# A change to a kernel

A Trainium2 kernel in raw Bass. Each change is traced through the code before it is run; then its result is given, and at the end why.

## The inputs

From the reference program:

~~~python
D_MODEL = 1024
BATCH = 1
SEQ = 128
DEPTH = 2
DEC_BATCH = 1
DEC_SEQ = 256
PAST_LEN = 128
GRID_W = 64
HEAD_DIM = 64
A_HEADS = 4
A_KV = 2
WINDOW = 128
B_HEADS = 4
B_KV = 2
Q_BLOCK = 128
ROPE_THETA = 10000.0
ROPE_QUARTER = HEAD_DIM // 4
SSM_HEADS = 8
SSM_HEAD_DIM = 64
D_SSM = SSM_HEADS * SSM_HEAD_DIM
SSM_GROUPS = 2
SSM_STATE = 64
CONV_W = 3
CHUNK = 128
XBC_DIM = D_SSM + 2 * SSM_GROUPS * SSM_STATE
D_MIX = A_HEADS * HEAD_DIM + B_HEADS * HEAD_DIM + D_SSM
IN_SIZES = (A_HEADS * HEAD_DIM, A_KV * HEAD_DIM, A_KV * HEAD_DIM,
            B_HEADS * HEAD_DIM, B_KV * HEAD_DIM, B_KV * HEAD_DIM,
            D_SSM, XBC_DIM, 2 * SSM_HEADS)
D_IN = (A_HEADS + 2 * A_KV + B_HEADS + 2 * B_KV) * HEAD_DIM + D_SSM + XBC_DIM + 2 * SSM_HEADS
N_EGROUPS = 4
EXPERTS_PER_GROUP = 4
N_EXPERTS = N_EGROUPS * EXPERTS_PER_GROUP
TOP_K_IN_GROUP = 2
D_EXPERT = 256
EPS = 1e-6
kernel_name = 'hymba_prefix_diffusion_step'
f32 = jnp.float32
~~~

The reference program's inputs, by name, type and shape:

~~~text
x_prompt: float32 [1, 128, 1024]
x_sample: float32 [1, 256, 1024]
cache_a_k: float32 [1, 2, 128, 2, 64]
cache_a_v: float32 [1, 2, 128, 2, 64]
cache_b_k: float32 [1, 2, 128, 2, 64]
cache_b_v: float32 [1, 2, 128, 2, 64]
state_ssm_fwd: float32 [1, 2, 8, 64, 64]
state_ssm_bwd: float32 [1, 2, 8, 64, 64]
c: float32 [1, 1024]
c_ctx: float32 [1024]
norm1_g: float32 [2, 1024]
norm2_g: float32 [2, 1024]
final_norm_g: float32 [1024]
w_ada: float32 [2, 1024, 6144]
b_ada: float32 [2, 6144]
w_in: float32 [2, 1024, 2320]
a_sink: float32 [2, 4]
q_norm_g: float32 [2, 64]
k_norm_g: float32 [2, 64]
conv_w: float32 [2, 3, 768]
conv_b: float32 [2, 768]
dt_bias: float32 [2, 2, 8]
a_log: float32 [2, 2, 8]
d_skip: float32 [2, 8]
ssm_norm_g: float32 [2, 512]
w_out: float32 [2, 1024, 1024]
w_router_group: float32 [2, 1024, 4]
b_router_group: float32 [2, 4]
w_router_expert: float32 [2, 1024, 16]
b_router_expert: float32 [2, 16]
w_gate: float32 [2, 16, 1024, 256]
w_up: float32 [2, 16, 1024, 256]
w_down: float32 [2, 16, 256, 1024]
~~~

## The kernel

This version passes the check below. Parts that the changes do not touch are left out, as marked.

~~~python
from contextlib import ExitStack
import numpy as np
import concourse.bass as bass
from concourse import mybir
from concourse.alu_op_type import AluOpType as ALU
ACT = mybir.ActivationFunctionType
F32 = mybir.dt.float32
F32R = mybir.dt.float32r
BF16 = mybir.dt.bfloat16
I32 = mybir.dt.int32
AX = mybir.AxisListType
P = 128
DEPTH, D, SEQ, DEC = 2, 1024, 128, 256
KD = D // P
TILES = (SEQ + DEC) // P
TOK = TILES * P
HD = 64
NH, NKV = 4, 2
SH, SG, DS = 8, 2, 512
XBC, DT = 768, 16
D_IN = 2320
OFF_B, OFF_Z, OFF_XBC, OFF_DT = 512, 1024, 1536, 2304
NG, EPG, FE = 4, 4, 256
NE = NG * EPG
EPS = 1e-6
SCALE = HD ** -0.5
BIG = 1e30
PIECE = 2048
RING = 8
WINDOW = 128
SH1, SC1, G1, SH2, SC2, G2 = (8 * i for i in range(6))
R_N1, R_N2, R_BADA, R_CW, R_CB, R_SG = 0, 8, 16, 64, 82, 88
N_PROW = 92
T_DTB, T_AL, T_DSK, T_SINK, T_BG, T_BE, T_GQK = 0, 16, 32, 40, 44, 48, 64
N_TAB = T_GQK + 6 * HD
names = ["ident", "incl_f", "incl_b", "after", "before", "ones", "iota"]
C_AT = {n: P * i for i, n in enumerate(names)}
C_MASK = P * len(names)
C_COS = C_MASK + 2 * DEC
C_SIN = C_COS + 2 * HD
N_CONST = C_SIN + 2 * HD
# ... lines 42 to 47 left out
    key = np.arange(DEC)[None, :]
# ... lines 49 to 60 left out
HEADS = [(m, t, h) for m in (1, 2, 0) for t in range(2) for h in range(NH)]
# ... lines 62 to 82 left out
def more_steps():
    return [s for p in range(1, TILES) for s in moe_steps(p)]
def layer_steps(l):
    ada = [("ada", l, t, k) for t in (1, 2) for k in range(KD)]
    ahead = [("ada", l + 1, 0, k) for k in range(KD)] if l + 1 < DEPTH else []
    s = [("norm", 0)] + ada[:3] + [("xbc",), ("rows", 0), ("ssm_in", 0), ("prep", 0), ("seg", 0), ("rows", 1), ("ssm_y", 0),
         ("ssm_in", 1), ("turn_qk", 0), ("seg", 1), ("prep", 1), ("rows_last",), ("ssm_y", 1), ("ssm_in", 2),
         ("turn_qk", 1), ("prep", 2), ("seg", 2), ("silu_z",)]
    s += [("ssm_y", 2), ("turn_qk", 2), ("ssm_off", 1), ("ssm_off", 2)]
    heads = head_steps()
    rest = ada[3:8] + [("ada_turn", l, 1)] + ada[8:14]
    done = 0
    for i, h in enumerate(heads):
        s.append(h)
        want = len(rest) * (i + 1) // len(heads)
        s += rest[done:want]
        done = want
    s += [("gate",)] + ada[14:] + [("turn_mix",), ("ada_turn", l, 2), ("wout",), ("norm", 1)] + ahead[:3]
    s += [("router",), ("hrow",)] + ahead[3:6] + [("rank",)] + ahead[6:]
    if ahead:
        s.append(("ada_turn", l + 1, 0))
    return s + moe_steps(0) + [("more",)]
def build(nc, a, a_out):
    PASSES = TILES
    pieces = [("ada", 0, 0, k) for k in range(KD)]
    more_pieces = []
    STEPS = [layer_steps(l) for l in range(DEPTH)]
# ... lines 110 to 133 left out
    with ExitStack() as ctx:
        def sb(name, shape, dt=F32, c=ctx):
            return c.enter_context(nc.sbuf_tensor(name, shape, dt))[:]
        all_sems = {}
        def sem(name):
            all_sems[name] = ctx.enter_context(nc.semaphore(name))
            return all_sems[name]
        def counter():
            n = [0]
            def more():
                n[0] += 1
                return n[0]
            return more
        xT = sb("xT", [P, KD, TOK])
        hT = sb("hT", [P, KD, TOK])
        ring = sb("ring", [P, RING, PIECE])
        const = sb("const", [P, N_CONST])
        pcol = sb("pcol", [P, 2 * N_PROW + 24])
        tab = sb("tab", [P, DEPTH, N_TAB])
        silu_c = sb("silu_c", [P, KD, 32])
        ada_rows = sb("ada_rows", [P, 512])
        prow = ada_rows[:, 0:3 * P].rearrange("p (i c) -> p i c", i=3)
# ... lines 156 to 160 left out
        mask_b = sb("mask_b", [P, 2, DEC], BF16)
        nsink = sb("nsink", [P, DEPTH, NH])
        a_exp = sb("a_exp", [P, DEPTH, DT])
        ctx_rows = sb("ctx_rows", [P, DEPTH, 4, NKV * HD])
        ckT = sb("ckT", [P, DEPTH, 2, P])
        h0 = hT.rearrange("p c t -> p (c t)")[:, 0:DEPTH * 512].rearrange("p (l d j g n) -> p l d j g n", l=DEPTH, d=2, j=2, g=2)
        h0T = sb("h0T", [P, DEPTH, 2, 2 * P])
        wr = sb("wr", [P, DEPTH, KD, NG + NE])
        small = sb("small", [P, 32])
        flag = sb("flag", [P, DEPTH], I32)
        def c_(name, n=P):
            return const[:, C_AT[name]:C_AT[name] + n]
        mix = ExitStack()
        with mix:
            row = sb("row", [P, TILES, 1024], c=mix)
            z = sb("z", [P, TILES, DS], c=mix)
            xbc = sb("xbc", [P, 6, TOK], c=mix)
            qkT = sb("qkT", [P, 6, TOK], c=mix)
            pT = sb("pT", [P, 3, 3 * P], c=mix)
            y = sb("y", [P, TILES, DS], c=mix)
            xs = sb("xs", [P, DS], c=mix)
            bro = sb("bro", [P, P], c=mix)
            gm = sb("gm", [P, 2, 2, P], c=mix)
            xd = sb("xd", [P, 2, SH, HD], c=mix)
# ... lines 185 to 216 left out
        psum = ctx.enter_context(nc.psum_tensor("psum", [P, 8, 512], F32))[:]
        bank_full = [sem(f"bank{b}_full") for b in range(8)]
        bank_read = [sem(f"bank{b}_read") for b in range(8)]
        ring_full = [sem(f"ring{b}_full") for b in range(RING)]
        pieces_used = sem("pieces_used")
        const_in, x_in, prow_in, tab_in, cache_in, wr_in = (sem(n) for n in (
            "const_in", "x_in", "prow_in", "tab_in", "cache_in", "wr_in"))
        dve_step, act_step, pool_step = (sem(n) for n in ("dve_step", "act_step", "pool_step"))
        out_sem = [sem(f"out{i}") for i in range(6)]
        y_out = sem("y_out")
        cols_ready, siluc_ready = sem("cols_ready"), sem("siluc_ready")
        setup_act, setup_dve = sem("setup_act"), sem("setup_dve")
        sig, per = {}, {}
        dve_steps, act_steps, pool_steps = counter(), counter(), counter()
# ... lines 231 to 249 left out
        def more(key):
            return key[0] in ("selT", "cwg", "xg", "gu", "hidT", "yg", "sc", "gate", "up", "down") and key[2] > 0
        def raised(name, l, p):
            return more_sig[l][name] if p else sig[name]
        def times(name, l, p, n):
            return (p - 1 if p else l) * per[name] + n
        def fill(key, b=None):
            if b is None:
                turn[0] = (turn[0] + 1) % 7
                b = turn[0]
            n_reads, n_fills = (more_reads[key[1]], more_fills[key[1]]) if more(key) else (reads, fills)
            before = n_reads[b]
            n_reads[b] += 1
            n_fills[b] += 1
            uses[key], read_at[key] = (b, n_fills[b]), n_reads[b]
            return read_sem(key), before
        def read_sem(key):
            return (more_read[key[1]] if more(key) else bank_read)[uses[key][0]]
        def full_sem(key):
            return (more_full[key[1]] if more(key) else bank_full)[uses[key][0]]
        def bank(key):
            return psum[:, uses[key][0], :]
        def filled(key):
            return full_sem(key), 1
        def full(key):
            return full_sem(key), uses[key][1]
        def was_read(key):
            return read_sem(key), 1
        def taken(key):
            return read_sem(key), read_at[key]
        def landed(key):
            n = piece_at[key]
            return (more_ring[key[1]] if more(key) else ring_full)[n % RING], 16 * (n // RING + 1)
        def slot(key):
            return ring[:, piece_at[key] % RING, :]
        def used(key):
            if more(key):
                release[key] = (more_used[key[1]], more_used_count[key[1]]())
            else:
                release[key] = (pieces_used, used_count())
            return release[key][0], 1
        def used_with(key, filling):
            release[key] = full(filling)
# ... lines 293 to 308 left out
        def _(pe):
            ident = c_("ident")
            def ada(l, t, k):
                key = ("ada", l, t)
                pe.wait_ge(*landed(("ada", l, t, k)))
                w = slot(("ada", l, t, k))
                if k == 0:
                    pe.wait_ge(*fill(key, 7))
                for q in range(4):
                    last = pe.matmul(psum[32 * q:32 * q + 32, 7, :], silu_c[:, k, :], w[:, q * 512:(q + 1) * 512],
                                     start=(k == 0), stop=(k == KD - 1), skip_group_check=True,
                                     tile_position=(0, 32 * q))
                if k == KD - 1:
                    last.then_inc(*filled(key))
                    used_with(("ada", l, t, k), key)
                else:
                    last.then_inc(*used(("ada", l, t, k)))
            def ada_turn(l, t):
                pe.wait_ge(*taken(("ada", l, t)))
                pe.wait_ge(*fill(("adaT", l, t), 7))
                for i in range(4):
                    last = pe.transpose(psum[:, 7, i * P:(i + 1) * P], ada_rows[:, i * P:(i + 1) * P], ident)
                last.then_inc(*filled(("adaT", l, t)))
            pe.wait_ge(const_in, 16)
            pe.wait_ge(x_in, 32)
            for c in range(KD):
                pe.wait_ge(*fill(("xin", c)))
                dst = bank(("xin", c))
                for m in range(TILES):
                    last = pe.transpose(dst[:, m * P:(m + 1) * P], row[:, m, c * P:(c + 1) * P], ident)
                last.then_inc(*filled(("xin", c)))
            pe.wait_ge(prow_in, 16 * (6 * DEPTH + 3))
            pe.wait_ge(*fill(("pcol",)))
            dst = bank(("pcol",))
            for i, n in enumerate((N_PROW, N_PROW, 24)):
                last = pe.transpose(dst[:, i * N_PROW:i * N_PROW + n], prow[0:n, i, :], ident[0:n, 0:n])
            last.then_inc(*filled(("pcol",)))
            pe.wait_ge(siluc_ready, 1)
            for k in range(KD):
                ada(0, 0, k)
            pe.wait_ge(cache_in, 16 * 12 * DEPTH)
            for l in range(DEPTH):
                pe.wait_ge(*fill(("ck", l)))
                dst = bank(("ck", l))
                for t in range(2):
                    last = pe.transpose(dst[:, t * P:(t + 1) * P], ctx_rows[:, l, t, :], ident)
                last.then_inc(*filled(("ck", l)))
                pe.wait_ge(*fill(("h0", l)))
                dst = bank(("h0", l))
                for d in range(2):
                    for j in range(2):
                        last = pe.transpose(dst[:, d * 256 + j * P:d * 256 + (j + 1) * P],
                                            h0[:, l, d, j, :, :].rearrange("p g n -> p (g n)"), ident)
                last.then_inc(*filled(("h0", l)))
            pe.wait_ge(setup_dve, 1)
            pe.wait_ge(wr_in, 16 * 2 * DEPTH)
            ada_turn(0, 0)
            def sums(key, l, n, base):
                pe.wait_ge(*fill(key))
                dst = bank(key)
                for c in range(KD):
                    if c % 2 == 0:
                        pe.wait_ge(sig["sq"], base + c // 2 + 1)
                    last = pe.matmul(dst[:, 0:TOK], c_("ones"), sq[:, c, :], start=(c == 0), stop=(c == KD - 1))
                last.then_inc(*filled(key))
            def moe(l, kind, arg):
                if kind == "select":
                    p = arg[0]
                    pe.wait_ge(raised("sel", l, p), times("sel", l, p, 1))
# ... lines 378 to 467 left out
            for l in range(DEPTH):
                for step in STEPS[l]:
                    kind, arg = step[0], step[1:]
                    if kind == "norm":
                        n = arg[0]
                        sums(("ss", l, n), l, n, (2 * l + n) * 4)
                    elif kind == "ada":
                        ada(*arg)
                    elif kind == "ada_turn":
                        ada_turn(*arg)
                    elif kind == "xbc":
                        for c in range(6):
                            pe.wait_ge(*fill(("xbc", l, c)))
                        dsts = [bank(("xbc", l, c)) for c in range(6)]
                        pe.wait_ge(*fill(("dt", l)))
                        dtd = bank(("dt", l))
                        for i in range(KD // 2):
                            pe.wait_ge(*landed(("xbc", l, i)))
                            w = slot(("xbc", l, i))[:, 0:2 * (XBC + DT)].rearrange("p (k n) -> p k n", k=2)
                            for kk in range(2):
# ... lines 488 to 695 left out
                        used_with(("wout", l, 3), ("wout", l, KD - 1))
                    elif kind == "router":
                        n = NG + NE
                        pe.wait_ge(*fill(("logitsT", l)))
                        dst = bank(("logitsT", l))
                        for k in range(KD):
                            pe.wait_ge(sig["h"], per["h"] * l + KD + k + 1)
# ... lines 703 to 754 left out
                    last.then_inc(*filled(("out", m, half)))
        @block.sync
        def _(sp):
            sp.dma_start(const, a["const"]).then_inc(const_in, 16)
            sp.dma_start(row[:, 0, :], a["x_prompt"][0]).then_inc(x_in, 16)
            sp.dma_start(row[:, 1:3, :], a["x_sample"][0].rearrange("(m p) d -> p m d", p=P)).then_inc(x_in, 16)
            def load(key, full_sem, n):
                dst = ring[:, n % RING, :]
                kind, l, at = key[0], key[1], key[2:]
                if kind == "ada":
                    t, k = at
                    src = a["w_ada"][l, k * P:(k + 1) * P, t * PIECE:(t + 1) * PIECE]
                elif kind == "xbc":
                    src = a["w_in"][l, 2 * at[0] * P:2 * (at[0] + 1) * P, OFF_XBC:D_IN].rearrange(
                        "(k p) n -> p k n", p=P)
                    dst = dst[:, 0:2 * (XBC + DT)].rearrange("p (k n) -> p k n", k=2)
                elif kind == "win":
                    src, dst = a["w_in"][l, at[0] * P:(at[0] + 1) * P, 0:OFF_XBC], dst[:, 0:OFF_XBC]
                elif kind == "wout":
                    src = a["w_out"][l, 2 * at[0] * P:2 * (at[0] + 1) * P, :].rearrange("(k p) n -> p k n", p=P)
                    dst = dst.rearrange("p (k n) -> p k n", k=2)
                elif kind == "down":
                    src = a["w_down"][l, at[1]].rearrange("(f p) n -> p f n", p=P)
                    dst = dst.rearrange("p (f n) -> p f n", f=2)
                else:
                    src = a["w_" + kind][l, at[1]].rearrange("(p t) f -> p (t f)", t=KD)
                sp.dma_start(dst, src).then_inc(full_sem, 16)
            for n, key in enumerate(pieces):
                if n >= RING:
                    sp.wait_ge(*release[pieces[n - RING]])
                load(key, ring_full[n % RING], n)
                l = key[1]
                if key != ("down", l, 0, NE - 1):
                    continue
                sp.wait_ge(sig["flag"], l + 1)
                over = sp.value_load(flag[0:1, l:l + 1], min_val=0, max_val=1)
                with sp.If(over != 0):
                    for former in pieces[n - RING + 1:n + 1]:
                        sp.wait_ge(*release[former])
                    for i, extra in enumerate(more_pieces):
                        if i >= RING:
                            sp.wait_ge(*release[(more_pieces[i - RING][0], l, *more_pieces[i - RING][1:])])
                        load((extra[0], l, *extra[1:]), more_ring[l][i % RING], i)
                    for extra in more_pieces[-RING:]:
                        sp.wait_ge(*release[(extra[0], l, *extra[1:])])
            for m in range(TILES):
                for half in range(2):
                    sp.wait_ge(*taken(("out", m, half)))
                dst = a_out[0][0] if m == 0 else a_out[1][0, (m - 1) * P:m * P, :]
                sp.dma_start(dst, row[:, m, :]).then_inc(y_out, 16)
            sp.wait_ge(y_out, 16 * TILES)
            for s in out_sem:
                sp.wait_ge(s, 16 * DEPTH)
        @block.scalar
        def _(act):
            for l in range(DEPTH):
                for name, r, n in (("norm1_g", R_N1, 8), ("norm2_g", R_N2, 8), ("b_ada", R_BADA, 48),
                                   ("conv_b", R_CB, 6), ("ssm_norm_g", R_SG, 4)):
                    act.dma_start(prow[r:r + n, l, :], a[name][l].rearrange("(r p) -> r p", p=P)).then_inc(prow_in, 16)
                act.dma_start(prow[R_CW:R_CW + 18, l, :],
                              a["conv_w"][l].rearrange("t (r p) -> (t r) p", p=P)).then_inc(prow_in, 16)
            for i, src in enumerate((a["final_norm_g"], a["c_ctx"], a["c"][0])):
                act.dma_start(prow[8 * i:8 * i + 8, 2, :], src.rearrange("(r p) -> r p", p=P)).then_inc(prow_in, 16)
            act.wait_ge(cols_ready, 1)
            act.activation(small[:, 0:16], pcol[:, 2 * N_PROW + 8:2 * N_PROW + 24], ACT.Exp, scale=-1.0)\
                .then_inc(setup_act, 1)
            for l in range(DEPTH):
                for name, at, n in (("dt_bias", T_DTB, 16), ("a_log", T_AL, 16), ("d_skip", T_DSK, 8),
                                    ("a_sink", T_SINK, 4), ("b_router_group", T_BG, 4), ("b_router_expert", T_BE, 16)):
                    src = a[name][l]
                    if len(src.shape) == 2:
                        src = src.rearrange("a b -> (a b)")
                    act.dma_start(tab[:, l, at:at + n], src.partition_broadcast(P)).then_inc(tab_in, 16)
                for name, at, n in (("q_norm_g", T_GQK, 4), ("k_norm_g", T_GQK + 4 * HD, 2)):
                    act.dma_start(tab[:, l, at:at + n * HD].rearrange("p (a b) -> p a b", a=n),
                                  a[name][l].unsqueeze(0).unsqueeze(0).to_broadcast((P, n, HD))).then_inc(tab_in, 16)
                for i, name in enumerate(("cache_a_k", "cache_b_k", "cache_a_v", "cache_b_v")):
                    act.dma_start(ctx_rows[:, l, i, :], a[name][0, l].rearrange("s k d -> s (k d)"))\
                        .then_inc(cache_in, 16)
                for d, name in enumerate(("state_ssm_fwd", "state_ssm_bwd")):
                    for j in range(2):
                        for g in range(2):
                            act.dma_start(h0[:, l, d, j, g, :],
                                          a[name][0, l, 4 * g + 2 * j:4 * g + 2 * j + 2].rearrange("h p n -> (h p) n"))\
                                .then_inc(cache_in, 16)
                act.dma_start(wr[:, l, :, 0:NG], a["w_router_group"][l].rearrange("(k p) n -> p k n", p=P))\
                    .then_inc(wr_in, 16)
                act.dma_start(wr[:, l, :, NG:], a["w_router_expert"][l].rearrange("(k p) n -> p k n", p=P))\
                    .then_inc(wr_in, 16)
            act.wait_ge(tab_in, 16 * 8 * DEPTH)
            act.activation(a_exp, tab[:, :, T_AL:T_AL + DT], ACT.Exp).then_inc(setup_act, 1)
            for l in range(DEPTH):
                act.wait_ge(*taken(("h0", l)))
            def ada(l, t):
                key = ("ada", l, t)
                act.wait_ge(*full(key))
                src = bank(key)
                act.copy(ada_rows, src).then_inc(*was_read(key))
            ada(0, 0)
            def norm(l, n):
                if n:
                    for s in out_sem:
                        act.wait_ge(s, 16 * (l + 1))
                for j in range(4):
                    for c in (2 * j, 2 * j + 1):
                        act.wait_ge(*taken(("xin", c) if not (l or n) else ("wout", l, c) if n else ("sc", l - 1, 0, c)))
                    ins = act.activation(sq[:, 2 * j:2 * j + 2, :], xT[:, 2 * j:2 * j + 2, :], ACT.Square)
                    ins.then_inc(sig["sq"], 1)
                key = ("ss", l, n)
                act.wait_ge(*full(key))
                src = bank(key)
                act.activation(src[:, 0:TOK], src[:, 0:TOK], ACT.Ln, bias=eps_col, scale=1.0 / D).then_inc(act_step, 1)
                act.wait_ge(act_step, act_steps())
                act.activation(src[:, 0:TOK], src[:, 0:TOK], ACT.Exp, scale=-0.5).then_inc(sig["rstd"], 1)
            act.wait_ge(setup_dve, 1)
            def moe(l, kind, arg):
                if kind == "select":
                    p = arg[0]
                    if p:
                        act.wait_ge(*full(("sc", l, p - 1, KD - 1)))
                    for g in range(NG):
                        key = ("selT", l, p, g)
                        act.wait_ge(*full(key))
                        src = bank(key)
                        act.copy(selT[:, g, :], src[:, 0:TOK]).then_inc(*was_read(key))
                elif kind == "gather":
                    p = arg[0]
                    for t in range(0, KD, 2):
                        gathered(act, act.copy, l, p, t)
                elif kind == "gu":
                    p, e = arg
                    act.wait_ge(*full(("gu", l, p, e)))
                    src = bank(("gu", l, p, e))
                    if e >= 2:
                        act.wait_ge(*taken(("gu", l, p, e - 2)))
                    act.activation(sg[:, e % 2, :], src[:, 0:FE], ACT.Silu).then_inc(raised("sgl", l, p), 1)
                elif kind == "turn_hid":
                    p, e = arg
                    key = ("hidT", l, p, e)
                    act.wait_ge(*full(key))
                    src = bank(key)
                    act.copy(hidT[:, e % 2, :], src[:, 0:2 * P]).then_inc(*was_read(key))
                elif kind == "down":
                    p, e = arg
                    if e % EPG == EPG - 1:
                        g = e // EPG
                        for half in range(2):
                            act.wait_ge(*full(("yg", l, p, g, half)))
                            src = bank(("yg", l, p, g, half))
                            act.copy(y_hi[:, g, half * 512:(half + 1) * 512], src).then_inc(raised("yhi", l, p), 1)
            for l in range(DEPTH):
                for step in STEPS[l]:
                    kind, arg = step[0], step[1:]
                    if kind == "norm":
                        norm(l, arg[0])
                    elif kind == "ada" and arg[2] == KD - 1:
                        ada(arg[0], arg[1])
                    elif kind == "xbc":
                        for c in range(6):
                            act.wait_ge(*taken(("xbc", l, c)))
                            act.activation(xbc[:, c, :], xbc[:, c, :], ACT.Silu).then_inc(sig["xbc_silu"], 1)
                        act.wait_ge(sig["dt_na"], per["dt_na"] * l + 1)
                        ins = act.activation(dtw[:, 1, :], dtw[:, 1, :], ACT.Exp)
# ... lines 918 to 1058 left out
        def _(dve):
# ... lines 1060 to 1062 left out
            dve.wait_ge(dve_step, dve_steps())
            dve.wait_ge(const_in, 16)
            dve.tensor_copy(ident_b, c_("ident"))
            dve.tensor_copy(mask_b, const[:, C_MASK:C_MASK + 2 * DEC].rearrange("p (b k) -> p b k", b=2))
            dve.memset(silu_c, 0.0).then_inc(dve_step, 1)
            dve.wait_ge(dve_step, dve_steps())
            for c in range(KD):
                key = ("xin", c)
                dve.wait_ge(*full(key))
                src = bank(key)
                dve.tensor_copy(xT[:, c, :], src[:, 0:TOK]).then_inc(*was_read(key))
            key = ("pcol",)
            dve.wait_ge(*full(key))
            src = bank(key)
            dve.tensor_copy(pcol, src[:, 0:2 * N_PROW + 24]).then_inc(*was_read(key))
            dve.wait_ge(*taken(key))
            dve.sem_inc(cols_ready, 1)
            dve.wait_ge(setup_act, 1)
            ts(small[:, 0:16], small[:, 0:16], 1.0, None, ALU.add).then_inc(dve_step, 1)
            dve.wait_ge(dve_step, dve_steps())
            dve.reciprocal(small[:, 16:32], small[:, 0:16]).then_inc(dve_step, 1)
            dve.wait_ge(dve_step, dve_steps())
            tt(silu_c[:, :, 0:2].rearrange("p k j -> p j k"), pcol[:, 2 * N_PROW + 8:2 * N_PROW + 24].rearrange("p (j k) -> p j k", j=2),
               small[:, 16:32].rearrange("p (j k) -> p j k", j=2), ALU.mult).then_inc(siluc_ready, 1)
            dve.wait_ge(tab_in, 16 * 8 * DEPTH)
            ts(nsink, tab[:, :, T_SINK:T_SINK + NH], -1.0, None, ALU.mult).then_inc(setup_dve, 1)
            for l in range(DEPTH):
                key = ("ck", l)
                dve.wait_ge(*full(key))
                src = bank(key)
                dve.tensor_copy(ckT[:, l, :, :].rearrange("p t s -> p (t s)"), src[:, 0:2 * P]).then_inc(*was_read(key))
                key = ("h0", l)
                dve.wait_ge(*full(key))
                src = bank(key)
                dve.tensor_copy(h0T[:, l, :, :].rearrange("p t s -> p (t s)"), src).then_inc(*was_read(key))
            def ada(l, t):
                key = ("adaT", l, t)
                dve.wait_ge(*full(key))
                src = bank(key).rearrange("p (i q j) -> p q i j", i=4, q=4)[:, :, :, 0:2]
                bias = pcol[:, l * N_PROW + R_BADA + 16 * t:l * N_PROW + R_BADA + 16 * (t + 1)]
                tt(mods[:, l, 16 * t:16 * (t + 1), :].rearrange("p (q i) j -> p q i j", q=4), src,
                   bias.rearrange("p (q i) -> p q i", q=4).unsqueeze(3).to_broadcast((P, 4, 4, 2)), ALU.add).then_inc(*was_read(key))
                dve.wait_ge(*taken(key))
                if t != 1:
                    n = t // 2
                    sc = (SC1, SC2)[n]
                    gain = pcol[:, l * N_PROW + (R_N1, R_N2)[n]:l * N_PROW + (R_N1, R_N2)[n] + KD]
                    stt(amul[:, l, n, :, :], mods[:, l, sc:sc + KD, :], 1.0,
                             gain.unsqueeze(2).to_broadcast((P, KD, 2)), ALU.add, ALU.mult).then_inc(dve_step, 1)
                    dve.wait_ge(dve_step, dve_steps())
            ada(0, 0)
            def norm(l, n):
                key = ("ss", l, n)
                dve.wait_ge(sig["rstd"], 2 * l + n + 1)
                dve.wait_ge(*full(key))
                src = bank(key)[:, 0:TOK].unsqueeze(1).to_broadcast((P, 4, TOK))
                for half in range(2):
                    ins = tt(hT[:, 4 * half:4 * half + 4, :], xT[:, 4 * half:4 * half + 4, :], src, ALU.mult)
                    if half:
                        ins.then_inc(*was_read(key))
                        dve.wait_ge(*taken(key))
                    else:
                        ins.then_inc(dve_step, 1)
                        dve.wait_ge(dve_step, dve_steps())
                    for c in range(4 * half, 4 * half + 4):
                        if l == DEPTH:
                            ts(hT[:, c, :], hT[:, c, :], pcol[:, 2 * N_PROW + c:2 * N_PROW + c + 1],
                                           None, ALU.mult).then_inc(sig["h"], 1)
                            continue
                        for j, part in ((0, slice(0, P)), (1, slice(P, TOK))):
                            ins = ts(hT[:, c, part], hT[:, c, part], amul[:, l, n, c, j:j + 1],
                                     mods[:, l, (SH1, SH2)[n] + c, j:j + 1], ALU.mult, ALU.add)
                        ins.then_inc(sig["h"], 1)
# ... lines 1136 to 1164 left out
            def moe(l, kind, arg):
                if kind == "select":
                    p = arg[0]
                    if p:
                        dve.wait_ge(*full(("xg", l, p - 1, KD - 1)))
                    for m in range(TILES):
                        for g in range(NG):
                            ins = ts(sel[:, m, g, :], c_("iota"), rt[:, 18 + p, m, g:g + 1], None, ALU.is_equal)
                    ins.then_inc(raised("sel", l, p), 1)
                    key = ("cwg", l, p)
                    dve.wait_ge(*full(key))
                    src = bank(key)
                    dve.tensor_copy(cwg.rearrange("p g j -> p (g j)"), src[:, 0:NE]).then_inc(*was_read(key))
                    dve.wait_ge(*taken(key))
                elif kind == "gather":
                    p = arg[0]
                    for t in range(1, KD, 2):
                        gathered(dve, dve.tensor_copy, l, p, t)
                elif kind == "gu":
                    p, e = arg
                    key = ("gu", l, p, e)
                    dve.wait_ge(raised("sgl", l, p), times("sgl", l, p, e + 1))
                    if e >= 2:
                        dve.wait_ge(*full(("hidT", l, p, e - 2)))
                    src = psum[:, uses[key][0], :]
                    stt(hid[:, e % 2, :], sg[:, e % 2, :], cwg[:, e // EPG, e % EPG:e % EPG + 1],
                                      src[:, FE:2 * FE], ALU.mult, ALU.mult).then_inc(*was_read(key))
                elif kind == "down":
                    p, e = arg
                    if e % EPG == EPG - 1:
                        g = e // EPG
                        for half in range(2):
                            key = ("yg", l, p, g, half)
                            part = slice(half * 512, (half + 1) * 512)
                            dve.wait_ge(raised("yhi", l, p), times("yhi", l, p, 2 * g + half + 1))
                            tt(y_lo[:, g, part], psum[:, uses[key][0], :],
                                             y_hi[:, g, part].bitcast(F32), ALU.subtract).then_inc(*was_read(key))
                elif kind == "scatter":
                    for c in range(KD):
                        residual(("sc", l, arg[0], c), c, l, G2)
            for l in range(DEPTH):
                for step in STEPS[l]:
# ... lines 1207 to 1209 left out
                    elif kind == "ada_turn":
                        ada(*arg)
                    elif kind == "xbc":
                        key = ("dt", l)
                        dve.wait_ge(*full(key))
                        src = bank(key)
                        bias = tab[:, l, T_DTB:T_DTB + DT].unsqueeze(1).to_broadcast((P, TILES, DT))
                        tt(dtw[:, 0, :].rearrange("p (m n) -> p m n", n=DT),
                                         src[:, 0:TILES * DT].rearrange("p (m n) -> p m n", n=DT), bias, ALU.add).then_inc(*was_read(key))
                        dve.wait_ge(*taken(key))
                        stt(dtw[:, 1, :], dtw[:, 0, :], -1.0, dtw[:, 0, :], ALU.mult, ALU.min).then_inc(sig["dt_na"], 1)
# ... lines 1221 to 1250 left out
                        if l == 0:
                            dve.wait_ge(setup_act, 2)
                        stt(dav, dts, -1.0, a_exp[:, l, :].unsqueeze(1).to_broadcast((P, TILES, DT)),
                                         ALU.mult, ALU.mult).then_inc(sig["da"], 1)
                    elif kind == "prep":
                        m = arg[0]
                        dve.wait_ge(*taken(("row", l, m, 0)))
                        dve.wait_ge(*taken(("row", l, m, 1)))
# ... lines 1259 to 1473 left out
        def _(pool):
            tt = pool.tensor_tensor
            pool.wait_ge(const_in, 16)
            pool.wait_ge(tab_in, 16 * 8 * DEPTH)
            for l in range(DEPTH):
                for step in STEPS[l]:
                    if step[0] != "ssm_in":
                        continue
                    m = step[1]
                    pool.wait_ge(sig["da"], per["da"] * l + 1)
                    if m:
                        pool.wait_ge(*full(("seg", l, m - 1, 1, 1)))
                    for d, tri in enumerate(("incl_f", "incl_b")):
                        ins = tt(ud[:, d, :, :], c_(tri).unsqueeze(1).to_broadcast((P, SH, P)),
                                 dav[:, m, 8 * d:8 * d + 8].unsqueeze(2).to_broadcast((P, SH, P)), ALU.mult)
                    ins.then_inc(sig["ud"], 1)
                    pool.wait_ge(*taken(("xs", l, m)))
                    pool.wait_ge(*taken(("cum", l, m)))
                    if m:
                        pool.wait_ge(*taken(("ydiag", l, m - 1)))
                    xh = xs.rearrange("p (h n) -> p h n", h=SH)
                    tt(yx.rearrange("p (h n) -> p h n", h=SH), xh,
                                    tab[:, l, T_DSK:T_DSK + SH].unsqueeze(2).to_broadcast((P, SH, HD)), ALU.mult).then_inc(sig["yx"], 1)
                    if m:
                        pool.wait_ge(*full(("state", l, m - 1)))
                    for d in range(2):
                        ins = tt(xd[:, d, :, :], xh,
                                 dts[:, m, 8 * d:8 * d + 8].unsqueeze(2).to_broadcast((P, SH, HD)), ALU.mult)
                    ins.then_inc(pool_step, 1)
                    pool.wait_ge(pool_step, pool_steps())
                    for d in range(2):
                        ins = tt(xdd[:, d, :, :], xd[:, d, :, :],
                                 ex[:, m, 16 + 8 * d:24 + 8 * d].unsqueeze(2).to_broadcast((P, SH, HD)), ALU.mult)
                    ins.then_inc(sig["xd"], 1)
_INS = ["x_prompt", "x_sample", "cache_a_k", "cache_a_v", "cache_b_k", "cache_b_v", "state_ssm_fwd",
# ... lines 1509 to 1511 left out
_OUTS = [(1, SEQ, D), (1, DEC, D)] + [(1, DEPTH, SEQ, NKV, HD)] * 4 + [(1, DEPTH, SH, HD, 64)] * 2
def kernel(**inputs):
# ... lines 1514 to 1518 left out
    a = {n: nc.dram_tensor("in_" + n, v.shape, F32, kind="ExternalInput").ap() for n, v in arrays.items()}
    outs = [nc.dram_tensor(f"out_{i}", s, F32, kind="ExternalOutput").ap() for i, s in enumerate(_OUTS)]
# ... lines 1521 to 1524 left out
~~~

## The check

Each version is built for the chip and then run in the instruction-level simulator with its race detector on. The run must end, and the outputs must be finite and agree with the reference within bounds. A version can fail by a data race, a semaphore race, a deadlock, NaN or inf, wrong values, a read of memory that it has not written, or a refusal by the build. The simulator fills memory that was never written with NaN and refuses most reads of bytes that still belong to an earlier tile.

## Change 1, to the kernel above

~~~diff
--- before.py
+++ after.py
@@ -85,7 +85,8 @@
 def layer_steps(l):
     ada = [("ada", l, t, k) for t in (1, 2) for k in range(KD)]
     ahead = [("ada", l + 1, 0, k) for k in range(KD)] if l + 1 < DEPTH else []
-    s = [("norm", 0)] + ada[:3] + [("xbc",), ("rows", 0), ("ssm_in", 0), ("prep", 0), ("seg", 0), ("rows", 1), ("ssm_y", 0),
+    s = [("norm", 0)] + ada[:3] + [("xbc",)] + ([("caches",)] if l == 0 else [])
+    s += [("rows", 0), ("ssm_in", 0), ("prep", 0), ("seg", 0), ("rows", 1), ("ssm_y", 0),
          ("ssm_in", 1), ("turn_qk", 0), ("seg", 1), ("prep", 1), ("rows_last",), ("ssm_y", 1), ("ssm_in", 2),
          ("turn_qk", 1), ("prep", 2), ("seg", 2), ("silu_z",)]
     s += [("ssm_y", 2), ("turn_qk", 2), ("ssm_off", 1), ("ssm_off", 2)]
@@ -163,7 +164,6 @@
         a_exp = sb("a_exp", [P, DEPTH, DT])
         ctx_rows = sb("ctx_rows", [P, DEPTH, 4, NKV * HD])
         ckT = sb("ckT", [P, DEPTH, 2, P])
-        h0 = hT.rearrange("p c t -> p (c t)")[:, 0:DEPTH * 512].rearrange("p (l d j g n) -> p l d j g n", l=DEPTH, d=2, j=2, g=2)
         h0T = sb("h0T", [P, DEPTH, 2, 2 * P])
         wr = sb("wr", [P, DEPTH, KD, NG + NE])
         small = sb("small", [P, 32])
@@ -178,6 +178,8 @@
             qkT = sb("qkT", [P, 6, TOK], c=mix)
             pT = sb("pT", [P, 3, 3 * P], c=mix)
             y = sb("y", [P, TILES, DS], c=mix)
+            h0 = y.rearrange("p m n -> p (m n)")[:, 0:DEPTH * 512].rearrange(
+                "p (l d j g n) -> p l d j g n", l=DEPTH, d=2, j=2, g=2)
             xs = sb("xs", [P, DS], c=mix)
             bro = sb("bro", [P, P], c=mix)
             gm = sb("gm", [P, 2, 2, P], c=mix)
@@ -219,8 +221,8 @@
         bank_read = [sem(f"bank{b}_read") for b in range(8)]
         ring_full = [sem(f"ring{b}_full") for b in range(RING)]
         pieces_used = sem("pieces_used")
-        const_in, x_in, prow_in, tab_in, cache_in, wr_in = (sem(n) for n in (
-            "const_in", "x_in", "prow_in", "tab_in", "cache_in", "wr_in"))
+        const_in, x_in, c_in, prow_in, tab_in, cache_in, wr_in = (sem(n) for n in (
+            "const_in", "x_in", "c_in", "prow_in", "tab_in", "cache_in", "wr_in"))
         dve_step, act_step, pool_step = (sem(n) for n in ("dve_step", "act_step", "pool_step"))
         out_sem = [sem(f"out{i}") for i in range(6)]
         y_out = sem("y_out")
@@ -337,32 +339,9 @@
                 for m in range(TILES):
                     last = pe.transpose(dst[:, m * P:(m + 1) * P], row[:, m, c * P:(c + 1) * P], ident)
                 last.then_inc(*filled(("xin", c)))
-            pe.wait_ge(prow_in, 16 * (6 * DEPTH + 3))
-            pe.wait_ge(*fill(("pcol",)))
-            dst = bank(("pcol",))
-            for i, n in enumerate((N_PROW, N_PROW, 24)):
-                last = pe.transpose(dst[:, i * N_PROW:i * N_PROW + n], prow[0:n, i, :], ident[0:n, 0:n])
-            last.then_inc(*filled(("pcol",)))
-            pe.wait_ge(siluc_ready, 1)
-            for k in range(KD):
-                ada(0, 0, k)
-            pe.wait_ge(cache_in, 16 * 12 * DEPTH)
-            for l in range(DEPTH):
-                pe.wait_ge(*fill(("ck", l)))
-                dst = bank(("ck", l))
-                for t in range(2):
-                    last = pe.transpose(dst[:, t * P:(t + 1) * P], ctx_rows[:, l, t, :], ident)
-                last.then_inc(*filled(("ck", l)))
-                pe.wait_ge(*fill(("h0", l)))
-                dst = bank(("h0", l))
-                for d in range(2):
-                    for j in range(2):
-                        last = pe.transpose(dst[:, d * 256 + j * P:d * 256 + (j + 1) * P],
-                                            h0[:, l, d, j, :, :].rearrange("p g n -> p (g n)"), ident)
-                last.then_inc(*filled(("h0", l)))
-            pe.wait_ge(setup_dve, 1)
-            pe.wait_ge(wr_in, 16 * 2 * DEPTH)
-            ada_turn(0, 0)
+            pe.wait_ge(c_in, 16 * 3)
+            pe.wait_ge(*fill(("ccol",)))
+            pe.transpose(bank(("ccol",))[:, 0:24], prow[0:24, 2, :], ident[0:24, 0:24]).then_inc(*filled(("ccol",)))
             def sums(key, l, n, base):
                 pe.wait_ge(*fill(key))
                 dst = bank(key)
@@ -371,6 +350,18 @@
                         pe.wait_ge(sig["sq"], base + c // 2 + 1)
                     last = pe.matmul(dst[:, 0:TOK], c_("ones"), sq[:, c, :], start=(c == 0), stop=(c == KD - 1))
                 last.then_inc(*filled(key))
+            pe.wait_ge(setup_dve, 1)
+            sums(("ss", 0, 0), 0, 0, 0)
+            pe.wait_ge(siluc_ready, 1)
+            pe.wait_ge(prow_in, 16 * 6 * DEPTH)
+            pe.wait_ge(*fill(("pcol",)))
+            dst = bank(("pcol",))
+            for i in range(DEPTH):
+                last = pe.transpose(dst[:, i * N_PROW:(i + 1) * N_PROW], prow[0:N_PROW, i, :], ident[0:N_PROW, 0:N_PROW])
+            last.then_inc(*filled(("pcol",)))
+            for k in range(KD):
+                ada(0, 0, k)
+            ada_turn(0, 0)
             def moe(l, kind, arg):
                 if kind == "select":
                     p = arg[0]
@@ -470,7 +461,23 @@
                     kind, arg = step[0], step[1:]
                     if kind == "norm":
                         n = arg[0]
-                        sums(("ss", l, n), l, n, (2 * l + n) * 4)
+                        if l or n:
+                            sums(("ss", l, n), l, n, (2 * l + n) * 4)
+                    elif kind == "caches":
+                        pe.wait_ge(cache_in, 16 * 12 * DEPTH)
+                        for lc in range(DEPTH):
+                            pe.wait_ge(*fill(("ck", lc)))
+                            dst = bank(("ck", lc))
+                            for t in range(2):
+                                last = pe.transpose(dst[:, t * P:(t + 1) * P], ctx_rows[:, lc, t, :], ident)
+                            last.then_inc(*filled(("ck", lc)))
+                            pe.wait_ge(*fill(("h0", lc)))
+                            dst = bank(("h0", lc))
+                            for d in range(2):
+                                for j in range(2):
+                                    last = pe.transpose(dst[:, d * 256 + j * P:d * 256 + (j + 1) * P],
+                                                        h0[:, lc, d, j, :, :].rearrange("p g n -> p (g n)"), ident)
+                            last.then_inc(*filled(("h0", lc)))
                     elif kind == "ada":
                         ada(*arg)
                     elif kind == "ada_turn":
@@ -696,6 +703,7 @@
                         used_with(("wout", l, 3), ("wout", l, KD - 1))
                     elif kind == "router":
                         n = NG + NE
+                        pe.wait_ge(wr_in, 16 * 2 * DEPTH)
                         pe.wait_ge(*fill(("logitsT", l)))
                         dst = bank(("logitsT", l))
                         for k in range(KD):
@@ -755,9 +763,35 @@
                     last.then_inc(*filled(("out", m, half)))
         @block.sync
         def _(sp):
+            for i, src in enumerate((a["final_norm_g"], a["c_ctx"], a["c"][0])):
+                sp.dma_start(prow[8 * i:8 * i + 8, 2, :], src.rearrange("(r p) -> r p", p=P)).then_inc(c_in, 16)
             sp.dma_start(const, a["const"]).then_inc(const_in, 16)
             sp.dma_start(row[:, 0, :], a["x_prompt"][0]).then_inc(x_in, 16)
             sp.dma_start(row[:, 1:3, :], a["x_sample"][0].rearrange("(m p) d -> p m d", p=P)).then_inc(x_in, 16)
+            def small_parameters():
+                for l in range(DEPTH):
+                    for name, at, n in (("dt_bias", T_DTB, 16), ("a_log", T_AL, 16), ("d_skip", T_DSK, 8),
+                                        ("a_sink", T_SINK, 4), ("b_router_group", T_BG, 4), ("b_router_expert", T_BE, 16)):
+                        src = a[name][l]
+                        if len(src.shape) == 2:
+                            src = src.rearrange("a b -> (a b)")
+                        sp.dma_start(tab[:, l, at:at + n], src.partition_broadcast(P)).then_inc(tab_in, 16)
+                    for name, at, n in (("q_norm_g", T_GQK, 4), ("k_norm_g", T_GQK + 4 * HD, 2)):
+                        sp.dma_start(tab[:, l, at:at + n * HD].rearrange("p (a b) -> p a b", a=n),
+                                      a[name][l].unsqueeze(0).unsqueeze(0).to_broadcast((P, n, HD))).then_inc(tab_in, 16)
+                    for i, name in enumerate(("cache_a_k", "cache_b_k", "cache_a_v", "cache_b_v")):
+                        sp.dma_start(ctx_rows[:, l, i, :], a[name][0, l].rearrange("s k d -> s (k d)"))\
+                            .then_inc(cache_in, 16)
+                    for d, name in enumerate(("state_ssm_fwd", "state_ssm_bwd")):
+                        for j in range(2):
+                            for g in range(2):
+                                sp.dma_start(h0[:, l, d, j, g, :],
+                                              a[name][0, l, 4 * g + 2 * j:4 * g + 2 * j + 2].rearrange("h p n -> (h p) n"))\
+                                    .then_inc(cache_in, 16)
+                    sp.dma_start(wr[:, l, :, 0:NG], a["w_router_group"][l].rearrange("(k p) n -> p k n", p=P))\
+                        .then_inc(wr_in, 16)
+                    sp.dma_start(wr[:, l, :, NG:], a["w_router_expert"][l].rearrange("(k p) n -> p k n", p=P))\
+                        .then_inc(wr_in, 16)
             def load(key, full_sem, n):
                 dst = ring[:, n % RING, :]
                 kind, l, at = key[0], key[1], key[2:]
@@ -780,6 +814,8 @@
                     src = a["w_" + kind][l, at[1]].rearrange("(p t) f -> p (t f)", t=KD)
                 sp.dma_start(dst, src).then_inc(full_sem, 16)
             for n, key in enumerate(pieces):
+                if n == RING:
+                    small_parameters()
                 if n >= RING:
                     sp.wait_ge(*release[pieces[n - RING]])
                 load(key, ring_full[n % RING], n)
@@ -813,45 +849,17 @@
                     act.dma_start(prow[r:r + n, l, :], a[name][l].rearrange("(r p) -> r p", p=P)).then_inc(prow_in, 16)
                 act.dma_start(prow[R_CW:R_CW + 18, l, :],
                               a["conv_w"][l].rearrange("t (r p) -> (t r) p", p=P)).then_inc(prow_in, 16)
-            for i, src in enumerate((a["final_norm_g"], a["c_ctx"], a["c"][0])):
-                act.dma_start(prow[8 * i:8 * i + 8, 2, :], src.rearrange("(r p) -> r p", p=P)).then_inc(prow_in, 16)
             act.wait_ge(cols_ready, 1)
             act.activation(small[:, 0:16], pcol[:, 2 * N_PROW + 8:2 * N_PROW + 24], ACT.Exp, scale=-1.0)\
                 .then_inc(setup_act, 1)
-            for l in range(DEPTH):
-                for name, at, n in (("dt_bias", T_DTB, 16), ("a_log", T_AL, 16), ("d_skip", T_DSK, 8),
-                                    ("a_sink", T_SINK, 4), ("b_router_group", T_BG, 4), ("b_router_expert", T_BE, 16)):
-                    src = a[name][l]
-                    if len(src.shape) == 2:
-                        src = src.rearrange("a b -> (a b)")
-                    act.dma_start(tab[:, l, at:at + n], src.partition_broadcast(P)).then_inc(tab_in, 16)
-                for name, at, n in (("q_norm_g", T_GQK, 4), ("k_norm_g", T_GQK + 4 * HD, 2)):
-                    act.dma_start(tab[:, l, at:at + n * HD].rearrange("p (a b) -> p a b", a=n),
-                                  a[name][l].unsqueeze(0).unsqueeze(0).to_broadcast((P, n, HD))).then_inc(tab_in, 16)
-                for i, name in enumerate(("cache_a_k", "cache_b_k", "cache_a_v", "cache_b_v")):
-                    act.dma_start(ctx_rows[:, l, i, :], a[name][0, l].rearrange("s k d -> s (k d)"))\
-                        .then_inc(cache_in, 16)
-                for d, name in enumerate(("state_ssm_fwd", "state_ssm_bwd")):
-                    for j in range(2):
-                        for g in range(2):
-                            act.dma_start(h0[:, l, d, j, g, :],
-                                          a[name][0, l, 4 * g + 2 * j:4 * g + 2 * j + 2].rearrange("h p n -> (h p) n"))\
-                                .then_inc(cache_in, 16)
-                act.dma_start(wr[:, l, :, 0:NG], a["w_router_group"][l].rearrange("(k p) n -> p k n", p=P))\
-                    .then_inc(wr_in, 16)
-                act.dma_start(wr[:, l, :, NG:], a["w_router_expert"][l].rearrange("(k p) n -> p k n", p=P))\
-                    .then_inc(wr_in, 16)
-            act.wait_ge(tab_in, 16 * 8 * DEPTH)
-            act.activation(a_exp, tab[:, :, T_AL:T_AL + DT], ACT.Exp).then_inc(setup_act, 1)
-            for l in range(DEPTH):
-                act.wait_ge(*taken(("h0", l)))
             def ada(l, t):
                 key = ("ada", l, t)
                 act.wait_ge(*full(key))
                 src = bank(key)
                 act.copy(ada_rows, src).then_inc(*was_read(key))
-            ada(0, 0)
             def norm(l, n):
+                if not (l or n):
+                    act.wait_ge(*taken(("xin", KD - 1)))
                 if n:
                     for s in out_sem:
                         act.wait_ge(s, 16 * (l + 1))
@@ -907,9 +915,14 @@
                     kind, arg = step[0], step[1:]
                     if kind == "norm":
                         norm(l, arg[0])
+                        if not (l or arg[0]):
+                            ada(0, 0)
                     elif kind == "ada" and arg[2] == KD - 1:
                         ada(arg[0], arg[1])
                     elif kind == "xbc":
+                        if l == 0:
+                            act.wait_ge(tab_in, 16 * 8 * DEPTH)
+                            act.activation(a_exp, tab[:, :, T_AL:T_AL + DT], ACT.Exp).then_inc(setup_act, 1)
                         for c in range(6):
                             act.wait_ge(*taken(("xbc", l, c)))
                             act.activation(xbc[:, c, :], xbc[:, c, :], ACT.Silu).then_inc(sig["xbc_silu"], 1)
@@ -1063,7 +1076,8 @@
             dve.wait_ge(dve_step, dve_steps())
             dve.wait_ge(const_in, 16)
             dve.tensor_copy(ident_b, c_("ident"))
-            dve.tensor_copy(mask_b, const[:, C_MASK:C_MASK + 2 * DEC].rearrange("p (b k) -> p b k", b=2))
+            dve.tensor_copy(mask_b, const[:, C_MASK:C_MASK + 2 * DEC].rearrange("p (b k) -> p b k", b=2))\
+                .then_inc(setup_dve, 1)
             dve.memset(silu_c, 0.0).then_inc(dve_step, 1)
             dve.wait_ge(dve_step, dve_steps())
             for c in range(KD):
@@ -1071,10 +1085,10 @@
                 dve.wait_ge(*full(key))
                 src = bank(key)
                 dve.tensor_copy(xT[:, c, :], src[:, 0:TOK]).then_inc(*was_read(key))
-            key = ("pcol",)
+            key = ("ccol",)
             dve.wait_ge(*full(key))
             src = bank(key)
-            dve.tensor_copy(pcol, src[:, 0:2 * N_PROW + 24]).then_inc(*was_read(key))
+            dve.tensor_copy(pcol[:, 2 * N_PROW:2 * N_PROW + 24], src[:, 0:24]).then_inc(*was_read(key))
             dve.wait_ge(*taken(key))
             dve.sem_inc(cols_ready, 1)
             dve.wait_ge(setup_act, 1)
@@ -1084,17 +1098,11 @@
             dve.wait_ge(dve_step, dve_steps())
             tt(silu_c[:, :, 0:2].rearrange("p k j -> p j k"), pcol[:, 2 * N_PROW + 8:2 * N_PROW + 24].rearrange("p (j k) -> p j k", j=2),
                small[:, 16:32].rearrange("p (j k) -> p j k", j=2), ALU.mult).then_inc(siluc_ready, 1)
-            dve.wait_ge(tab_in, 16 * 8 * DEPTH)
-            ts(nsink, tab[:, :, T_SINK:T_SINK + NH], -1.0, None, ALU.mult).then_inc(setup_dve, 1)
-            for l in range(DEPTH):
-                key = ("ck", l)
-                dve.wait_ge(*full(key))
-                src = bank(key)
-                dve.tensor_copy(ckT[:, l, :, :].rearrange("p t s -> p (t s)"), src[:, 0:2 * P]).then_inc(*was_read(key))
-                key = ("h0", l)
-                dve.wait_ge(*full(key))
-                src = bank(key)
-                dve.tensor_copy(h0T[:, l, :, :].rearrange("p t s -> p (t s)"), src).then_inc(*was_read(key))
+            key = ("pcol",)
+            dve.wait_ge(*full(key))
+            src = bank(key)
+            dve.tensor_copy(pcol[:, 0:2 * N_PROW], src[:, 0:2 * N_PROW]).then_inc(*was_read(key))
+            dve.wait_ge(*taken(key))
             def ada(l, t):
                 key = ("adaT", l, t)
                 dve.wait_ge(*full(key))
@@ -1210,6 +1218,10 @@
                     elif kind == "ada_turn":
                         ada(*arg)
                     elif kind == "xbc":
+                        if l == 0:
+                            dve.wait_ge(tab_in, 16 * 8 * DEPTH)
+                            ts(nsink, tab[:, :, T_SINK:T_SINK + NH], -1.0, None, ALU.mult).then_inc(dve_step, 1)
+                            dve.wait_ge(dve_step, dve_steps())
                         key = ("dt", l)
                         dve.wait_ge(*full(key))
                         src = bank(key)
@@ -1252,6 +1264,17 @@
                             dve.wait_ge(setup_act, 2)
                         stt(dav, dts, -1.0, a_exp[:, l, :].unsqueeze(1).to_broadcast((P, TILES, DT)),
                                          ALU.mult, ALU.mult).then_inc(sig["da"], 1)
+                    elif kind == "caches":
+                        for lc in range(DEPTH):
+                            key = ("ck", lc)
+                            dve.wait_ge(*full(key))
+                            src = bank(key)
+                            dve.tensor_copy(ckT[:, lc, :, :].rearrange("p t s -> p (t s)"), src[:, 0:2 * P])\
+                                .then_inc(*was_read(key))
+                            key = ("h0", lc)
+                            dve.wait_ge(*full(key))
+                            src = bank(key)
+                            dve.tensor_copy(h0T[:, lc, :, :].rearrange("p t s -> p (t s)"), src).then_inc(*was_read(key))
                     elif kind == "prep":
                         m = arg[0]
                         dve.wait_ge(*taken(("row", l, m, 0)))
~~~

### Trace

1. Hunks in order.
- `layer_steps`: `("caches",)` enters layer 0 after `("xbc",)`.
- Buffers: `h0` moves from a view of `hT` to a view of `y`.
- Semaphores: `c_in` is new.
- PE setup: `ccol` transpose, then `sums(("ss", 0, 0), ...)`, then `pcol`, `ada`, `ada_turn`. Cache transposes move to "caches", and the `wr_in` wait moves to "router".
- SP: three `c_in` DMAs come first; `small_parameters()` runs at `n == RING`.
- ACT: parameter DMAs leave; `a_exp` moves to "xbc"; `ada(0, 0)` follows norm 0; the `h0` waits go; a `("xin", KD - 1)` wait comes in.
- DVE: `setup_dve` now rides on `mask_b`; `pcol` is filled in two parts; `nsink` moves to "xbc"; `ckT`/`h0T` copies move to "caches".

2. `pcol` in two parts. The c rows come from three SP DMAs, and PE waits `c_in, 16 * 3`, the full 48. The layer rows come from 6 ACT DMAs per layer, and PE waits `prow_in, 16 * 6 * DEPTH` = 192, also the full count. Rows 0-8, 8-16, 16-64, 64-82, 82-88 and 88-92 cover `N_PROW` = 92, so `prow[0:N_PROW, i, :]` holds no unwritten row. DVE puts 24 columns at 184..207 from `ccol` and 184 columns at 0..183 from `pcol`. ACT reads 192..207 after `cols_ready`, disjoint from the later copy. All 208 columns are written under the offsets that later code reads.

3. Is `prow` overwritten too early, being `ada_rows[:, 0:3 * P]`? ACT's `act.copy(ada_rows, src)` waits for `full(("ada", 0, 0))`, raised by the last matmul of `ada(0, 0, 7)`. Both prow transposes precede it on PE, and the Trainium skill states that MATMULs (a transpose being one) start and complete in program order. The DMAs were already waited on before those transposes. No overlap.

4. Banks. Printed code rotates over seven banks; taking the start as 0, the eight `xin` fills take 1,2,3,4,5,6,0,1, `ccol` takes 2, `ss` 3, `pcol` 4. `xbc` takes 5,6,0,1,2,3 and `dt` 4. `ck0`, `h0_0`, `ck1`, `h0_1` take 5,6,0,1. Every fill has one reader increment: `ccol` and `pcol` by DVE copies, `ss` by the second half of DVE's norm, the caches by DVE copies. `fill` counts in PE program order and the waits use these counts, whatever the starting turn. `ada` and `adaT` remain on bank 7, alternating ACT and DVE reads. No new bank shares two unserialised users.

5. Is there a cycle in the new setup? PE does `xin`, `ccol`, waits `setup_dve`, then `sums`. DVE raises `setup_dve` before its `xin` copies, copies all eight, copies `ccol`, raises `cols_ready`, waits `setup_act` 1. ACT gives that Exp, waits `setup_dve`, enters norm 0, and writes four Square groups (`sq` reaches 4). PE waits 1,2,3,4 at c = 0,2,4,6 and finishes `ss`. ACT then does Ln, Exp, `rstd`, and waits for `ada`. DVE meanwhile raises `siluc_ready` without needing `ss`, then waits for `pcol`. PE takes `siluc_ready`, transposes `pcol`, runs eight ada pieces, and waits for ACT's copy in `ada_turn`. ACT reaches that copy because `norm` comes first. DVE then takes `adaT` and finally norm 0. The chain has no back edge. PE skips the repeated sum through `if l or n`.

6. SP. The first eight pieces are exactly the `("ada", 0, 0, k)` pieces, loaded without a wait. At n = 8 `small_parameters()` issues all DMAs before `release[pieces[0]]` is waited on, so nothing that PE needs hides behind a ring release. Counts: `tab_in` 8 per layer, wait 256; `cache_in` 4 + 8 per layer, wait 384; `wr_in` 2 per layer, wait 64. Each wait is for the whole count, so no partial mix of DMA completions can meet it.

7. Removed ACT waits on `taken(("h0", l))`. What did they protect? `sq`'s declaration is left out, so its storage is not shown. The printed new wait `act.wait_ge(*taken(("xin", KD - 1)))` precedes the first Square, and it implies that all PE reads of `row` completed. If `sq` shares `row`, that closes the early-write hazard; if it shares `hT`, the cache states no longer live there. A sharing with `y` would collide with the new `h0`, and no printed line suggests it: `sq` must hold 8 × 384 elements, against `y`'s 3 × 512 floats.

8. `h0` in `y`. It needs 1024 columns and `y` has 1536. DMAs write it freely early on; PE waits `cache_in` before reading. The first y results belong to `ssm_y`, after "caches" in every engine's step order. DVE passes `full(("h0", lc))` for both layers before leaving its branch, so its later writes of `y` are ordered. An ACT or Pool write driven by a bank that PE fills after "caches" is ordered by PE's completion order. Before "caches" no printed line touches `y`; the exact `y` writers are left out.

9. `setup_dve` now means less. It formerly followed `nsink`; now it follows `mask_b`, with `ident_b` and the waited-on opening DVE lines before it. `nsink` is written in "xbc" and completed by `dve.wait_ge(dve_step, dve_steps())`; only after that does DVE raise `dt_na`, which ACT waits for in the same step. An ACT read of `nsink` in the heads is therefore ordered. The extra `dve_step` increment is paired with its own `dve_steps()` call, so the counts stay exact.

10. `a_exp`: ACT waits `tab_in` 256, then raises `setup_act` to 2; DVE waits `setup_act, 2` before `dav`. ACT needs nothing from DVE's later work to reach that point. Pool keeps its own `tab_in` wait. `wr` is read in "router" behind the new PE wait.

11. Does "caches" stall? PE's fills wait for `xbc` reads, which DVE does in its preceding step. DVE copies in the same order ck0, h0_0, ck1, h0_1. Nothing in DVE's printed "xbc" lines needs a PE fill made after "caches". ACT shows no caches branch; the middle of its dispatch is left out, as is the code that builds `pieces` from `STEPS`.

12. Are `ckT` and `h0T` complete before PE reads them? The attention heads and `ssm_off` come after many more fills; banks 5,6,0,1 are filled again, and each fill waits for the copy's read increment. `ssm_y` also rests on DVE's later `prep`. An earlier `h0T` reader in unseen lines is the residual doubt.

13. Operands: DMAs go from DRAM to SBUF, the transposes are fp32 into PSUM, and DVE reads one PSUM input per copy. One semaphore is added and no buffer grows. A pass is forecast. The riskiest new access is `h0` inside `y`, closed by the "caches" position ahead of `ssm_y` together with `full(("h0", lc))`; the remaining doubt lies in unseen aliases of `sq` and `y`.

Verdict before the run: it passes the check (chance of passing: 80 in 100).

### Result

The version passed the check.

## Why change 1 passed

A near version failed with a data race:

~~~text
RaceCondition: Single-core race (core 0)
WRITE(ada_rows) without proper synchronization with prior op READ(ada_rows) which is PE instruction #66, but this WRITE is only synchronized with PE instructions through #65.
Prior Instruction I-147 :  PE Matmult wait:S[bank4_read]>=1 out=[dt.float32@psum_set+2048:[[4096, 128], [1, 92]]] in=[dt.float32@const_set:[[1664, 92], [1, 92]], dt.float32@ada_rows_set:[[512, 92], [1, 128]]] start_tensor_calc=True stop_tensor_calc=True is_transpose=True tile_size=(128, 128) tile_position=(0, 0) 
[cut]
~~~

From that version to this one (the hunks that bear on the fault; 3 others are left out):

~~~diff
--- before.py
+++ after.py
@@ -354,6 +354,4 @@
             sums(("ss", 0, 0), 0, 0, 0)
             pe.wait_ge(siluc_ready, 1)
-            for k in range(KD):
-                ada(0, 0, k)
             pe.wait_ge(prow_in, 16 * 6 * DEPTH)
             pe.wait_ge(*fill(("pcol",)))
@@ -362,4 +360,6 @@
                 last = pe.transpose(dst[:, i * N_PROW:(i + 1) * N_PROW], prow[0:N_PROW, i, :], ident[0:N_PROW, 0:N_PROW])
             last.then_inc(*filled(("pcol",)))
+            for k in range(KD):
+                ada(0, 0, k)
             ada_turn(0, 0)
             def moe(l, kind, arg):
~~~

The easiest place to break was `ada_rows`, because `prow = ada_rows[:, 0:3 * P]` shares its bytes. ACT's `act.copy(ada_rows, src)` overwrites the parameter rows that PE's `pcol` transposes read. ACT waits only for `full(("ada", 0, 0))`, raised by the last matmul of `ada(0, 0, 7)`.

In this version PE issues the `pcol` transposes first, then `for k in range(KD): ada(0, 0, k)`. The Trainium skill states that MATMULs start and complete in program order, so that increment covers the earlier reads. The `ccol` transpose comes earlier still.

The near version ran the `ada` loop before `pe.wait_ge(prow_in, ...)` and the `pcol` transposes. Its message names a WRITE of `ada_rows` ordered only through PE instruction #65, against the read in #66. The printed prior instruction is a transpose of 92 rows of `ada_rows_set` into `[1, 92]` columns, so it is a `pcol` transpose; the writer is likely ACT's copy, since the message does not name it. The rule comes from the code and the message: here the writer's wait must cover a PE matmul or transpose at or after the last read. Three other hunks are left out, so what they change is not shown; the printed move of the `ada` loop alone puts the `pcol` reads before the increment that ACT waits for.

On a chip. No chip run of this version is shown, and a pass in the simulator leaves that open.

The trace in hindsight. The forecast was right. Step 3 decided it: it found the `prow`/`ada_rows` sharing and closed it by PE order, the pair in the near version's message. Step 6's counts hold: with `DEPTH` = 2 the waits are 16 * 8 * 2 = 256, 16 * 12 * 2 = 384 and 16 * 2 * 2 = 64. Step 2's `prow_in` 192 and `c_in` 48 also recount correctly. Steps 7, 8 and 12 rested on left-out lines: the storage of `sq`, the writers of `y` and the readers of `h0T`. The pass settles those doubts for the simulator only. Step 4 assumed a starting turn of 0.

To carry over. When setup work is reordered around a buffer that has two names, check that the semaphore the overwriting engine waits on covers the last read under the other name: for reads by PE matmuls or transposes, an increment on the last of them or on a later matmul or transpose does.
